# A change to a kernel

A Trainium2 kernel in Tile. Each change is traced through the code before it is run; then its result is given, and at the end why.

## The inputs

From the reference program:

~~~python
D_MODEL = 1024
BATCH = 1
SEQ = 256
DEPTH = 2
F_WIDTH = D_MODEL
F_GROUP_DIM = 128
F_GROUPS = F_WIDTH // F_GROUP_DIM
RET_HEADS = 4
RET_DK = D_MODEL // RET_HEADS
RET_DV = D_MODEL // RET_HEADS
RET_QK = RET_HEADS * RET_DK
RET_V = RET_HEADS * RET_DV
CHUNK = 128
ROPE_BASE = 10000.0
DECAY_OFFSET_FWD = 0.0
DECAY_OFFSET_BWD = 0.5
D_FF = 2816
CONV_WIDTH = 3
N_MOD = 6
EPS = 1e-6
IN_SIZES = (F_WIDTH, RET_QK, RET_QK, RET_V, RET_V, D_MODEL, D_MODEL)
D_IN = F_WIDTH + 2 * RET_QK + 2 * RET_V + 2 * D_MODEL
GRID_W = 64
CTX_LEN = 256
POOL_WINDOWS = (2, 4, 8, 16)
POOL_GROUPS = 4
POOL_GROUP_DIM = D_MODEL // 16
POOL_WIDTH = POOL_GROUPS * POOL_GROUP_DIM
SGU_CHUNK = 128
SGU_HEADS = 4
SGU_HEAD_DIM = D_MODEL // 16
SGU_WIDTH = SGU_HEADS * SGU_HEAD_DIM
NA_HEAD_DIM = 64
NA_HEADS = D_MODEL // 128
NA_WIDTH = NA_HEADS * NA_HEAD_DIM
NA_KH = 8
NA_KW = 16
ROPE_THETA = 10000.0
N_BRANCH = 3
D_FF_2 = 4 * D_MODEL
P_END = POOL_WIDTH
U_END = P_END + SGU_WIDTH
def setup_inputs(seed=0):
    out = dict(first_inputs(seed))
    for name, value in second_inputs(seed + 1).items():
        if name != "x":
            out[name + "_2"] = value
    return out
def setup_inputs(seed=0):
    import zlib
    import numpy as np
    out = dict(_drawn_inputs(seed))
    spreads = {}
    factors = {'norm1_g': 7.263,
     'norm2_g': 5.8,
     'conv_b': 6.13,
     'final_g': 7.514,
     'ctx_2': 21.432,
     'pool_scale_2': 2.693,
     'na_rpb_2': 61.472,
     'c_ctx_2': 8.0,
     'norm1_g_2': 3.673,
     'norm2_g_2': 4.448,
     'sgu_b_2': 5.993}
    for name, (base, spread) in spreads.items():
        noise = np.random.default_rng([zlib.crc32(name.encode()), seed]).standard_normal(out[name].shape)
        drawn = base * np.exp(spread * noise) if base else spread * noise
        out[name] = jnp.asarray(drawn.astype(out[name].dtype))
    for name, factor in factors.items():
        out[name] = (out[name] * factor).astype(out[name].dtype)
    return out
~~~

## The kernel

This version passes the check below. Parts that the changes do not touch are left out, as marked.

~~~python
from contextlib import ExitStack, contextmanager
import numpy as np
import concourse.bass as bass
import concourse.tile as tile
from concourse import mybir
from concourse.masks import make_identity
F32 = mybir.dt.float32
F32R = mybir.dt.float32r
AF = mybir.ActivationFunctionType
ALU = mybir.AluOpType
AX = mybir.AxisListType
D = 1024
T = 256
KT = D // 128
DFF1 = 2816
M1 = DFF1 // 128
# ... lines 17 to 23 left out
N_BLOCKS = (2 * (D * 7 * D + 3 * D * D + D * 2 * DFF1 + DFF1 * D)
            + D * 512 + 2 * (D * 5376 + D * D + D * D + 2 * D * DFF2)) // BLOCK
N_UNITS = N_BLOCKS // 8
ENDS = (2336 // 8, 3336 // 8, N_UNITS)
COLS = {}
# ... lines 29 to 34 left out
ET = mybir.EngineType
PE, ACT, DVE = ET.PE, ET.Activation, ET.DVE
RATES1 = ((0.33, 0.45, 0.5, 0, 0.2, 0.75), (0.55, 0.55, 0.55, 0, 0.42, 0.9))
RATES2 = dict(pooling=0.1, attention=0.25, merge=1.7, out=1.2, ffn=1.9)
STEPS = (0.8, 0.5)
LOW_POOL, SQ_POOL = (1, 3, 5, 7), (3, 4, 5, 6)
class Stream:
    def __init__(self, nc, ws):
        self.nc, self.ws = nc, ws
# ... lines 44 to 77 stand in the diff
        for f in due:
            f()
        self.credit = min(self.credit + self.per_unit, 1.99)
        if self.steps and self.credit >= 1:
            self.credit -= 1
            self.steps.pop(0)()
    def defer(self, units, f):
        self.later.append((self.n // 8 + units, f))
    def flush(self):
        while self.later:
            self.later.sort(key=lambda x: x[0])
            self.later.pop(0)[1]()
        while self.steps:
            self.steps.pop(0)()
    def take(self, name, l, r0, c0, w=1):
        o = self.n % 8
        assert o + w <= 8
        if o == 0:
            self._unit()
        for i in range(w):
            self.req.append((name, l, r0, c0 + 128 * i))
        self.n += w
        s = slice(o * 128, (o + w) * 128)
        return self.hi[:, s], self.lo[:, s]
def build(ctx, tc, a, out):
    nc = tc.nc
    PS = bass.MemoryType.PSUM
    def pool(name, bufs=1, space=None, c=ctx):
        kw = {} if space is None else {"space": space}
        return c.enter_context(tc.tile_pool(name=name, bufs=bufs, reuse_waits="tile", **kw))
    gl = pool("gl")
    rawa = pool("rawa", 2)
    wa = pool("wa", 2)
    modp = pool("modw", 4)
    cvp = pool("cv", 2)
    smp = pool("sm", 4)
# ... lines 114 to 116 left out
    ps_s = pool("ps_s", 2, PS)
    ps_at = pool("ps_at", 2, PS)
    st = Stream(nc, a["ws"])
    cur = {}
    def tt(tag, name, shape, dt=F32):
        tag = cur["alias"].get(tag, tag)
        return cur["tp"].tile(list(shape), dt, name=name, tag=tag, bufs=cur["bufs"][tag])
# ... lines 124 to 126 left out
    def in_order(*engines):
        traced = nc.cur_bb.bb.instructions
        n = len(traced)
        yield
        last = {}
        for i in traced[n:]:
            if i.engine in engines:
                if i.engine in last:
                    tc.add_manual_dep(i, last[i.engine].name, mybir.DependencyInfo(mybir.DependencyClass.NoSync, mybir.DependencyReason.DATA),
                                      reason="in_order")
                last[i.engine] = i
# ... lines 138 to 141 left out
    def split(src, hi, lo):
        nc.scalar.copy(hi, src)
        nc.vector.tensor_sub(lo, src, hi.bitcast(F32))
    def late_split(src, hi, lo):
        def late():
            nc.scalar.copy(hi, src)
            follow(st.cast)
            nc.vector.tensor_sub(lo, src, hi.bitcast(F32))
            follow(st.sub)
        st.defer(1, late)
# ... lines 152 to 158 left out
    nc.scalar.activation(csil, ck, AF.Tanh, scale=0.5)
    nc.vector.scalar_tensor_tensor(out=csil, in0=csil, scalar=1.0, in1=ck, op0=ALU.add, op1=ALU.mult)
    nc.vector.tensor_scalar(out=cs[:, :, 0], in0=csil, scalar1=0.5, scalar2=None, op0=ALU.mult)
    cvec = {}
    junk = gl.tile([128, D], F32, name="junk")
    def silu(v):
        c, t = cvp.tile([128, D], F32, name="cvec"), modp.tile([128, D], F32, name="mraw")
        nc.sync.dma_start(c, a["cvec"][v])
        nc.scalar.activation(t, c, AF.Tanh, scale=0.5)
        nc.vector.tensor_scalar(out=c, in0=c, scalar1=0.5, scalar2=None, op0=ALU.mult)
        nc.vector.scalar_tensor_tensor(out=c, in0=t, scalar=1.0, in1=c, op0=ALU.add, op1=ALU.mult)
        cvec[v] = c
# ... lines 171 to 179 left out
    def col(name, i, n=1):
        o = COLS[name] + i
        late = o >= COLS["conv_w"]
        o -= COLS["conv_w"] if late else 0
        return cols[late][:, o:o + n]
# ... lines 185 to 189 left out
    traced = nc.cur_bb.bb.instructions
    def follow(prev):
        tc.add_manual_dep(traced[-1], prev.name, mybir.DependencyInfo(mybir.DependencyClass.NoSync, mybir.DependencyReason.DATA), reason="pace")
    def gemv_wide(raw):
        ps = ps_at.tile([128, 512], F32, name="at")
        for i in range(KT):
            g = i // 2
            nc.tensor.matmul(ps[32 * g:32 * g + 32, 0:256], cs[:, i, :], raw[:, i, :], start=(i % 2 == 0), stop=(i % 2 == 1))
        part = tt("ro", "part", (128, 256))
        nc.scalar.copy(part, ps[:, 0:256])
        return part
    def columns_wide(k, part):
        c = ps_at.tile([128, 512], F32, name="at")
        for i in range(2):
            nc.tensor.matmul(c[:, i:i + 1], part[:, 128 * i:128 * i + 128], ones, start=True, stop=True)
        for i, p in enumerate((1, 0)):
            nc.vector.tensor_tensor(out=mods[0, 0, p][:, :, k], in0=c[:, i:i + 1], in1=col("ada_b", 8 * p + k), op=ALU.add)
    def gemv(b, l, p, k):
        if l is None:
            return [lambda: None, lambda: silu(k)]
        raw = modp.tile([128, D], F32, name="mraw")
        def load():
            nc.sync.dma_start(raw, a["mw"][((b * 2 + l) * 6 + p) * KT + k])
            follow(st.dma)
        def dot(v):
            nc.vector.tensor_tensor_reduce(out=junk if b and not v else raw, in0=raw, in1=cvec[2 * b if v else b], scale=1.0,
                                           scalar=col("b_mod_2" if b else "ada_b", l * 48 + 8 * p + k), op0=ALU.mult, op1=ALU.add,
                                           accum_out=mods[b, l, p][:, v, k:k + 1])
            follow(st.sub)
# ... lines 219 to 224 left out
    pace = dict(rate=0, credit=0.0)
    flying = []
    def advance():
        for key, steps in flying:
            steps.pop(0)()
        flying[:] = [x for x in flying if x[1]]
    def on_unit(u):
        advance()
        pace["credit"] = min(pace["credit"] + pace["rate"], 3)
        while todo and pace["credit"] >= 1 + (todo[0][0] == 1):
            key = todo.pop(0)
            pace["credit"] -= 1 + (key[0] == 1)
            steps = gemv(*key)
            steps.pop(0)()
            if steps:
                flying.append((key, steps))
    st.on_unit = on_unit
# ... lines 242 to 248 left out
    def fm(reqs, rhs, fresh=False, at=None):
        p = ps_mm.tile([128, 512], F32, name="mm")
        n = rhs[0][0].shape[-1]
        late = []
        for i, (r, (xh, xl)) in enumerate(zip(reqs, rhs)):
# ... lines 254 to 256 left out
            if fresh:
                nc.tensor.matmul(p[:, :n], wh, xh, start=(i == 0), stop=False)
                nc.tensor.matmul(p[:, :n], wl, xh, start=False, stop=False)
                late.append((wh, xl))
            else:
                mm3(p[:, :n], wh, wl, xh, xl, i == 0, i == len(reqs) - 1)
        for i, (wh, xl) in enumerate(late):
            nc.tensor.matmul(p[:, :n], wh, xl, start=False, stop=(i == len(late) - 1))
        return p[:, :n]
    def two(reqs, rhs, put, then=(None, None), fresh=False):
        ws = [[st.take(*r) for r in q] for q in reqs]
        for s, f in zip((slice(0, 256), slice(256, 512)), then):
            part = [(xh[:, s], xl[:, s]) for xh, xl in rhs]
            for i, w in enumerate(ws):
# ... lines 271 to 273 left out
    def tm(name, l, c0, h, tts, fresh=False):
        ps = [ps_mm.tile([128, 2, 256], F32, name="mm") for _ in range(len(tts) // 2)]
        late = []
        for k in range(KT):
            wh, wl = st.take(name, l, 128 * k, c0, 2)
            for j, t in enumerate(tts):
                o = ps[j // 2][:, j % 2, :]
# ... lines 281 to 283 left out
                if fresh:
                    late.append((o, xl, wh, last))
# ... lines 286 to 288 left out
        for o, xl, wh, last in late:
            nc.tensor.matmul(o, xl, wh, start=False, stop=last)
        return ps
    def tms(name, l, c0, h, pre, fms):
        ps = [ps_mm.tile([128, 2, 256], F32, name="mm") for _ in range(4)]
        pf = [ps_s.tile([128, 2, 256], F32, name="sc") for _ in fms]
        ws, wf = {}, {}
        def lows(c, k):
            for t in range(2):
                nc.tensor.matmul(ps[c][:, t, :], h(k, slice(t * 128, t * 128 + 128))[1], ws[c, k][0], start=False, stop=(k == KT - 1 and t == 1))
# ... lines 299 to 301 left out
        def take(k, parts=(0, 1)):
            for c in range(4 if 0 in parts else 0):
                ws[c, k] = st.take(name, l, 128 * k, c0 + 256 * c, 2)
            for i, f in enumerate(fms if 1 in parts else ()):
                for j in range(2):
                    wf[i, j, k] = st.take(name, l, 128 * k, f + 128 * j)
        pre(-1, -1, take)
        for c in range(4):
            for t in range(2):
                nc.tensor.matmul(ps[c][:, t, :], h(0, slice(t * 128, t * 128 + 128))[0], ws[c, 0][0], start=(t == 0), stop=False)
        for k in range(KT):
            for c in range(4):
                pre(k, c, take)
                wh, wl = ws[c, k]
                for t in range(2):
                    xh = h(k, slice(t * 128, t * 128 + 128))[0]
                    if k:
                        nc.tensor.matmul(ps[c][:, t, :], xh, wh, start=False, stop=False)
                    nc.tensor.matmul(ps[c][:, t, :], xh, wl, start=False, stop=False)
# ... lines 321 to 329 left out
        return ps, pf
    def sq_sums(xs, scale=None, tag="sq", meanwhile=None, run=True):
        acc = tt(tag, "acc", (128, 256))
        parts = [acc]
        for k, x in enumerate(xs):
            sq = acc if k == 0 else tt(tag, "sq", (128, 256))
            kw = {} if scale is None else dict(scale=scale[:, k:k + 1])
            if k == KT - 1 and scale is None:
# ... lines 338 to 340 left out
            if 0 < k < KT - 1:
                (nc.gpsimd if k in SQ_POOL else nc.vector).tensor_tensor(out=acc, in0=acc, in1=sq, op=ALU.add)
            elif k:
                parts.append(sq)
        if meanwhile:
            meanwhile()
        sums = lambda: token_sums(parts)
        return sums() if run else sums
    def token_sums(parts):
        ps = ps_s.tile([128, 512], F32, name="sc")
        for i, p in enumerate(parts):
            for t in range(2):
                nc.tensor.matmul(ps[:, t:t + 1], p[:, 128 * t:128 * t + 128], ones[:, 0:1],
                                 start=(i == 0 and t == 0), stop=(i == len(parts) - 1 and t == 1))
        return ps[:, 0:2]
    def rsqrt_cols(v):
        m = smp.tile([128, 2], F32, name="rs_v")
        r = smp.tile([128, 2], F32, name="rs_r")
        nc.scalar.activation(m, v, AF.Identity, scale=1.0 / D, bias=epsc)
        nc.gpsimd.tensor_tensor(out=r, in0=m, in1=mhalf, op=ALU.pow)
        return r
    def to_rows(r):
        bc = ps_at.tile([128, 512], F32, name="at")
# ... lines 364 to 366 left out
    def gain(sc, g):
        A = smp.tile([128, KT], F32, name="nA")
        nc.vector.scalar_tensor_tensor(out=A, in0=sc, scalar=1.0, in1=g, op0=ALU.add, op1=ALU.mult)
        return A
    def modulation(xs, A, bc, sh, dst):
# ... lines 372 to 375 left out
        def step(k):
            if k < KT:
                u = us[k] = tt(tags[k % len(tags)], "nu", (128, 256))
                nc.vector.scalar_tensor_tensor(out=u, in0=xs[k], scalar=A[:, k:k + 1], in1=bc, op0=ALU.mult, op1=ALU.mult)
                nc.scalar.activation(dst(k)[0], u, AF.Identity, bias=sh[:, k:k + 1])
            if k >= lag:
                k -= lag
                hi, lo = dst(k)
                if k in low_pool:
                    nc.scalar.activation(us[k], us[k], AF.Identity, bias=sh[:, k:k + 1])
                    nc.gpsimd.tensor_tensor(out=lo, in0=us[k], in1=hi.bitcast(F32), op=ALU.subtract)
                else:
                    nc.vector.scalar_tensor_tensor(out=lo, in0=us[k], scalar=sh[:, k:k + 1], in1=hi.bitcast(F32), op0=ALU.add, op1=ALU.subtract)
        return [lambda k=k: step(k) for k in range(KT + lag)]
    def norm_mod(xs, g, sc, sh, dst):
        A = gain(sc, g)
        return modulation(xs, A, to_rows(rsqrt_cols(sq_sums(xs))), sh, dst)
    class Ahead:
        def __init__(self, tags, xs, A, n=1, squares=False):
            self.A, self.xs = A, xs
            self.parts = [] if squares else None
            self.y = [v[:, i] for v in [tt(t, "y", (128, n, 2, 258), F32R) for t in tags] for i in range(n)]
            self.n = 0
        def upto(self, n):
            for k in range(self.n, n):
                if self.parts is not None:
                    self.square(k)
                hi, lo, A = self.y[k][:, 0, 0:256], self.y[k][:, 1, 0:256], self.A[:, k:k + 1]
                nc.scalar.activation(hi, self.xs[k], AF.Copy, scale=A)
                nc.vector.scalar_tensor_tensor(out=lo, in0=self.xs[k], scalar=A, in1=hi.bitcast(F32), op0=ALU.mult, op1=ALU.subtract)
            self.n = n
        def square(self, k):
# ... lines 408 to 412 left out
            if 0 < k < KT - 1:
                nc.vector.tensor_add(self.parts[0], self.parts[0], sq)
            else:
                self.parts.append(sq)
        def shift(self, sh):
            self.sh = sh
            for k, y in enumerate(self.y):
                v = sh[:, k:k + 1].broadcast_to((128, 2))
                nc.gpsimd.tensor_copy(y[:, 0, 256:258], v)
# ... lines 422 to 428 stand in the diff
                ats = [{4: lambda: box.append(sums())}, {1: lambda: self.rows(box[0])}, {}]
                ps = [self.product(r, at) for r, at in zip(reqs, ats)]
                steps = self.steps(dst)
                run(steps[:1])
                out = [self.finish(ps[0])]
# ... lines 434 to 452 stand in the diff
        def steps(self, dst):
            return modulation(self.xs, self.A, self.bc, self.sh, dst)
        def finish(self, p, to=None, func=AF.Identity, scale=1.0):
            s = smp.tile([128, 1], F32, name="shw")
            nc.vector.tensor_scalar(out=s, in0=p[:, 256:257], scalar1=scale, scalar2=None, op0=ALU.mult)
            t = tt("r", "t", (128, 256))
            nc.vector.tensor_mul(t, p[:, 0:256], self.bc)
            to = t if to is None else to
            nc.scalar.activation(to, t, func, bias=s, scale=scale)
            return to
    def run(steps):
        for f in steps:
            f()
# ... lines 466 to 469 left out
    def rstd_col(var, mul=1.0):
        v = smp.tile([128, 1], F32, name="rc_v")
        r = smp.tile([128, 1], F32, name="rc_r")
        nc.vector.tensor_scalar(out=v, in0=var, scalar1=EPS, scalar2=mul, op0=ALU.add, op1=ALU.mult)
# ... lines 474 to 478 left out
    with ExitStack() as c1:
        rawb, wb = pool("raw1", 2, c=c1), pool("w1", 1, c=c1)
        st.pools([rawa, rawa, rawb, rawb], [wa, wa, wb])
        k1 = pool("k1", c=c1)
        cur.update(tp=pool("t1", 1, c=c1), bufs=dict(
            A=2, B=2, C=1, kv=2, vh=2, vl=2, qh=2, ql=2, sg=2, dm=1, sm=1, yn=1, r=4, ro=2, gt=4, go=2, nu=3), alias=dict(sq="r", sqb="gt"), nus=["nu"] * 3 + ["go"] * 2 + ["gt"] * 3)
# ... lines 485 to 487 left out
        wide = [("A", 0), ("A", 1), ("B", 0), ("B", 1), ("kv", 0), ("kv", 1), ("C", 0)]
        def startup(dst):
            A = smp.tile([128, KT], F32, name="nA")
            g, sc, sh = col("norm1_g", 0, 8), mods[0, 0, 1][:, 0, :], mods[0, 0, 0][:, 0, :]
            parts = {}
            box = []
            def load(k):
                raw = tt(wide[k][0], "mraw8", (128, KT, 256)) if k < 7 else gp.tile([128, KT, 256], F32, name="mraw8", tag="g")
                for i in range(0, KT, 4 if k == 0 else KT):
                    n = slice(i, i + (4 if k == 0 else KT))
                    nc.sync.dma_start(raw[:, n], a["mw0"][k][:, n])
                return raw
            def gains(k):
                columns_wide(k, parts.pop(k))
                nc.vector.scalar_tensor_tensor(out=A[:, k:k + 1], in0=sc[:, k:k + 1], scalar=1.0, in1=g[:, k:k + 1], op0=ALU.add, op1=ALU.mult)
            def mod(k, between=None):
                u = tt("nu", "nu", (128, 256))
                nc.vector.scalar_tensor_tensor(out=u, in0=x[:, k, :], scalar=A[:, k:k + 1], in1=box[0], op0=ALU.mult, op1=ALU.mult)
                hi, lo = dst(k)
                if between:
                    between()
                nc.scalar.activation(hi, u, AF.Identity, bias=sh[:, k:k + 1])
                return lambda: nc.vector.scalar_tensor_tensor(out=lo, in0=u, scalar=sh[:, k:k + 1], in1=hi.bitcast(F32), op0=ALU.add, op1=ALU.subtract)
            def sums():
                ps = ps_s.tile([128, 512], F32, name="sc")
                parts = []
                for k in range(KT):
# ... lines 515 to 519 left out
                    if k == 0 or k > 5:
                        parts.append(sq)
                    else:
                        nc.vector.tensor_add(parts[0], parts[0], sq)
                for i, sq in enumerate(parts):
                    for t in range(2):
                        nc.tensor.matmul(ps[:, t:t + 1], sq[:, 128 * t:128 * t + 128], ones[:, 0:1],
                                         start=(i == 0 and t == 0), stop=(i == len(parts) - 1 and t == 1))
                return ps[:, 0:2]
            def pre(k, c, take):
                if c < 0:
                    raw = load(0)
                    nc.sync.dma_start(cols[0], a["cols"][:, :COLS["conv_w"]])
                    r = rsqrt_cols(sums())
                    parts[0] = gemv_wide(raw)
                    rows = to_rows(r)
                    bc = tt("go", "bc", (128, 256))
                    nc.vector.tensor_copy(bc, rows)
                    box.append(bc)
                    gains(0)
                    lo = mod(0, lambda: take(0, (0,)))
                    lo()
                    take(0, (1,))
                if k == 0 and c == 1:
                    parts[1] = gemv_wide(load(1))
                if c == (0 if k else 3) and 0 <= k < KT - 1:
                    gains(k + 1)
                    lo = mod(k + 1)
                    take(k + 1)
                    lo()
                if c == (2 if k else 4) and 0 <= k < KT - 2:
                    parts[k + 2] = gemv_wide(load(k + 2))
# ... lines 552 to 558 left out
        def load_constants(dep):
            after(rope[:, 0, 0:1], dep)
            nc.scalar.dma_start(rope, a["rope1"])
            for nm, w in (("dft1a", 256), ("dft1b", 256), ("dft2", 256)):
                raw = tt("vh", "dftraw", (128, 512))
                after(raw[:, 0:1], dep)
                nc.scalar.dma_start(raw[:, :w], a[nm])
                dh = k1.tile([128, w], F32R, name=nm + "h")
                dl = k1.tile([128, w], F32R, name=nm + "l")
# ... lines 568 to 573 stand in the diff
            hh, hl = gtile(S8, "hh"), gtile(S8, "hl")
            dst = lambda k: (hh[:, k, :], hl[:, k, :])
            if l == 0:
                pre = startup(dst)
            rhs = [(hh[:, k, :], hl[:, k, :]) for k in range(KT)]
            hk = lambda k, s: (hh[:, k, s], hl[:, k, s])
            win = lambda c0: [("w_in", l, 128 * k, c0) for k in range(KT)]
            def rotary(c0, dst, ps=None):
                p1, p2 = ps or (fm(win(c0), rhs), fm(win(c0 + 128), rhs))
                for j, (ca, cb, op) in enumerate(((cos, sin, ALU.subtract), (sin, cos, ALU.add))):
                    ta = tt("r", "ra", (128, 256))
                    tb = tt("r", "rb", (128, 256))
                    nc.vector.tensor_mul(ta, p1, ca)
                    nc.vector.tensor_mul(tb, p2, cb)
                    o = tt("ro", "ro", (128, 256))
                    nc.vector.tensor_tensor(out=o, in0=ta, in1=tb, op=op)
                    hi, lo = dst(j)
                    split(o, hi, lo)
# ... lines 592 to 600 stand in the diff
            def fourier(g):
                gs = slice(128 * g, 128 * g + 128)
                v = ps_s.tile([128, 512], F32, name="sc")
                for t in range(2):
                    ch, cl = dft["dft1b" if t else "dft1a"]
                    mm3(v[:, :256], Uh[:, t, gs], Ul[:, t, gs], ch, cl, t == 0, t == 1)
                vh = tt("vh", "vh", (128, 512), F32R)[:, :256]
                vl = tt("vl", "vl", (128, 512), F32R)[:, :256]
                split(v[:, :256], vh, vl)
                def second():
                    y = ps_at.tile([128, 512], F32, name="at")
# ... lines 612 to 619 left out
                    nc.vector.tensor_tensor(out=o[:, 1:128], in0=c, in1=sn, op=ALU.add)
                    nc.vector.tensor_tensor(out=o[:, 255:128:-1], in0=c, in1=sn, op=ALU.subtract)
                    split(o, yfh[:, g, :], yfl[:, g, :])
                st.defer(1, second)
            def gate_tanh(p):
                th = tt("gt", "gt", (128, 256))
                nc.scalar.activation(th, p, AF.Tanh, scale=0.5)
                return th
            us, ths = [], []
# ... lines 629 to 635 stand in the diff
                    pace["rate"] = RATES1[l][0]
                    if l == 0:
                        load_constants(mods[0, 0, 0][:, 0, 7:8])
                s = slice(256 * c, 256 * c + 256)
                split(p, Uh[:, :, s], Ul[:, :, s])
                if us and c == 1:
                    ths = [gate_tanh(v[:, j, :]) for v in lg for j in range(2)]
                for g in (2 * c, 2 * c + 1):
                    st.defer(1 + (g * 6 // 7 if us else g % 2), lambda g=g: fourier(g))
            def gated(c0, nm, lead, rr, put, ths=()):
                ths = list(ths)
                def logits(m):
                    ths.append(gate_tanh(fm(win(c0 + 128 * m), rhs)))
# ... lines 649 to 655 left out
            pace["rate"] = RATES1[l][1]
            yr = {}
            def retention(h, kv, qh, ql, box):
                kh, kl, vh_, vl_ = (kv[:, i] for i in range(4))
                dm = tt("dm", "dm", (128, 512))
                nc.scalar.dma_start(dm, a["dmask"][h])
                sps = ps_s.tile([128, 512], F32, name="sc")
                for jt in range(2):
                    for d in range(2):
                        js = slice(128 * jt, 128 * jt + 128)
                        mm3(sps[:, 256 * jt:256 * jt + 256], kh[:, d, js], kl[:, d, js], qh[:, d, :], ql[:, d, :], d == 0, d == 1)
                sm = tt("sm", "sm", (128, 512))
                nc.vector.tensor_mul(sm, sps, dm)
                sh_ = tt("vh", "vh", (128, 512), F32R)
                sl_ = tt("vl", "vl", (128, 512), F32R)
                split(sm, sh_, sl_)
                def second():
                    y = ps_at.tile([128, 2, 256], F32, name="at")
# ... lines 674 to 678 left out
                    for it in range(2):
# ... lines 680 to 686 left out
                        nc.scalar.activation(yn[:, it, :], y[:, it, :], AF.Identity, scale=r, bias=nm)
                    nc.vector.tensor_mul(yn, yn, box["sg"])
                    def third():
                        tps = ps_at.tile([128, 2, 256], F32, name="at")
# ... lines 691 to 694 left out
                            yr.update(h=tt("A", "yrh", S8, F32R), l=tt("A", "yrl", S8, F32R))
                        split(tps, yr["h"][:, 2 * h:2 * h + 2, :], yr["l"][:, 2 * h:2 * h + 2, :])
                    st.defer(4, third)
                st.defer(2, second)
            def head(h):
                kv = kv0 if l and h == 0 else tt("kv", "kv", (128, 4, 2, 256), F32R)
                qh = tt("qh", "qh", (128, 2, T), F32R)
# ... lines 702 to 708 stand in the diff
                split(p, kv[:, 2], kv[:, 3])
                p, = tm("w_in", l, 4 * D + 256 * h, hk, (0, 1))
                sg = tt("sg", "sg", (128, 2, 256))
                nc.scalar.activation(sg, p, AF.Tanh, scale=0.5)
                nc.vector.scalar_tensor_tensor(out=sg, in0=sg, scalar=1.0, in1=p, op0=ALU.add, op1=ALU.mult)
                box["sg"] = sg
            head(0)
            if l == 0:
                head(1)
            gf = tt("C", "gf", S8)
            gated(5 * D, "w_fourier", 4, [(yfh[:, k, :], yfl[:, k, :]) for k in range(KT)],
                  lambda m, th, pb: nc.vector.scalar_tensor_tensor(out=gf[:, m, :], in0=th, scalar=1.0, in1=pb, op0=ALU.add, op1=ALU.mult), ths)
            for h in range(1 if l else 2, 4):
                head(h)
            pace["rate"] = RATES1[l][2]
            mh, ml = tt("B", "mh", S8, F32R), tt("B", "ml", S8, F32R)
            def put(m, th, pb):
                o = tt("go", "go", (128, 256))
# ... lines 727 to 732 stand in the diff
            h2, l2 = gtile(S8, "hh"), gtile(S8, "hl")
            y.shift(need(0, l, 3)[:, 0, :])
            up = lambda i: [("ffn_up", l, 128 * k, 128 * i) for k in range(KT)]
            pace["rate"] = RATES1[l][3]
            def residual_out(m):
                p = fm([("w_out", l, 128 * k, 128 * m) for k in range(KT)], [(mh[:, k, :], ml[:, k, :]) for k in range(KT)])
                nc.vector.scalar_tensor_tensor(out=x[:, m, :], in0=p, scalar=g1[:, m:m + 1], in1=x[:, m, :], op0=ALU.mult, op1=ALU.add)
# ... lines 740 to 753 stand in the diff
                    p = first.pop(0) if first else fm(up(i), rhs2, fresh=m == 1)
                    w = lambda t: col("conv_w", (l * 3 + t) * 44 + i)
                    zz = tt("r", "z", (128, 256))
                    nc.scalar.activation(zz, p, AF.Identity, scale=w(1), bias=col("conv_b", l * 44 + i))
                    nc.vector.scalar_tensor_tensor(out=zz[:, 1:], in0=p[:, :-1], scalar=w(0), in1=zz[:, 1:], op0=ALU.mult, op1=ALU.add)
                    nc.vector.scalar_tensor_tensor(out=zz[:, :-1], in0=p[:, 1:], scalar=w(2), in1=zz[:, :-1], op0=ALU.mult, op1=ALU.add)
                    z.append(zz)
# ... lines 761 to 772 stand in the diff
                cx = tt("C", "cx", S8)
                nc.scalar.dma_start(cx, a["ctx"])
                def context_sums():
                    box = sq_sums(tiles(cx))
                    st.defer(2, lambda: context_mod(to_rows(rsqrt_cols(box))))
                def context_mod(rows):
                    sc, sh = need(1, 0, 1)[:, 1, :], need(1, 0, 0)[:, 1, :]
# ... lines 780 to 788 stand in the diff
                    y.upto(m + 1)
            st.flush()
        closing = sq_sums(tiles(x)), sq_sums(tiles(x), col("final_g", 0, 8), "sqb")
    swap = [i ^ 1 for i in range(32)]
    gate_w = lambda l, i, m: [("w_in_2", l, 128 * k, 2304 + 1024 * i + 128 * m) for k in range(KT)]
    early = []
    eg = pool("eg")
    for l in range(2):
        with ExitStack() as c2:
# ... lines 798 to 801 left out
            if both:
                st.pools([rawa], [wa])
            else:
                rawb, wb = pool("raw3", 2, c=c2), pool("w3", 1, c=c2)
                st.pools([rawa, rawa, rawb, rawb], [wa, wa, wb], 4)
            st.per_unit = STEPS[l]
# ... lines 808 to 827 left out
            def values(hf, tts, vv=None):
                vv = tt("vv", "vv", (128, 4, 4, 2, 64), F32R) if vv is None else vv
                for i, p in zip(tts[::2], tm("w_in_2", l, 1792 + 256 * hf, hcol, tts)):
                    split(p.rearrange("p t (h d) -> p t h d", d=64), vv[:, i:i + 2, :, 0, :], vv[:, i:i + 2, :, 1, :])
                return vv
            if both:
# ... lines 834 to 836 left out
                A = gain(sc[:, 0, :], g)
# ... lines 838 to 840 left out
                r1 = rsqrt_cols(s1)
# ... lines 842 to 844 left out
                r2 = rsqrt_cols(v2)
                nc.vector.tensor_mul(r2, r2, r1)
                pace["rate"] = 0
                row1, row2 = to_rows(r1), to_rows(r2)
                vvs = [values(hf, (2, 3)) for hf in range(2)]
                run(modulation(tiles(x), Af, row2, sh[:, 0, :], lambda k: hcol(k, slice(0, 256))))
                def close(k0):
                    for k in range(k0, k0 + 4):
                        nc.vector.scalar_tensor_tensor(out=x[:, k, :], in0=x[:, k, :], scalar=fg[:, k:k + 1], in1=row1, op0=ALU.mult, op1=ALU.mult)
                for i in range(2):
                    st.defer(3 + i, lambda i=i: close(4 * i))
            rhs = [hcol(k, slice(0, N)) for k in range(KT)]
            rhsf = [hcol(k, slice(0, 512)) for k in range(KT)]
            win = lambda c0: [("w_in_2", l, 128 * k, c0) for k in range(KT)]
            def gate(i, m):
                pg = fm(gate_w(l, i, m), rhs)
                th = tt("gt", "gt", (128, N))
                nc.scalar.activation(th, pg, AF.Tanh, scale=0.5)
                return th
            pace["rate"] = RATES2["pooling"]
            po = tt("po", "po", (128, 2, 2, N), F32R)
            def pool_out(j, pdr):
                pp = ps_at.tile([128, 512], F32, name="at")
# ... lines 868 to 870 left out
                nc.scalar.activation(po[:, 0, j, :], pp[:, :N], AF.Copy, scale=scl)
                nc.vector.scalar_tensor_tensor(out=po[:, 1, j, :], in0=pp[:, :N], scalar=scl, in1=po[:, 0, j, :].bitcast(F32),
                                               op0=ALU.mult, op1=ALU.subtract)
            for j in range(2):
                p = fm(win(128 * j), rhs, fresh=both and j == 0)
# ... lines 876 to 879 left out
                add = lambda o, i0, i1: nc.vector.tensor_tensor(out=o, in0=i0, in1=i1, op=ALU.add)
                add(s2[:, :, 1:271], pb[:, :, 0:270], pb[:, :, 1:271])
                add(s4[:, :, 2:270], s2[:, :, 1:269], s2[:, :, 3:271])
                if j == 1:
                    add(s2[:, :, 4:268], s4[:, :, 2:266], s4[:, :, 6:270])
                    add(s4[:, :, 8:264], s2[:, :, 4:260], s2[:, :, 12:268])
# ... lines 886 to 893 left out
                st.defer(2, lambda j=j, pdr=pdr: pool_out(j, pdr))
            u = tt("kk", "u", (128, 2, 512))
            for j in range(2):
                p = fm(win(256 + 128 * j), rhs)
                nc.scalar.copy(u[:, j, :N], p)
            so = tt("so", "so", (128, 2, 2, N), F32R)
            def sgu(t, vnh, vnl):
                mx = ps_s.tile([128, 2, 256], F32, name="sc")
# ... lines 902 to 905 left out
                for hf in range(2):
                    r = slice(64 * hf, 64 * hf + 64)
                    nc.vector.tensor_tensor(out=mt[r], in0=mx[r, :, 128 * hf:128 * hf + 128], in1=sgb[r], op=ALU.add)
# ... lines 909 to 911 left out
            for t, p in enumerate([v[:, i, :] for v in tm("w_in_2", l, 512, hcol, range(nt)) for i in range(2)]):
# ... lines 913 to 921 left out
                st.defer(1 + t // 2, lambda t=t, v=vnh: sgu(t, v[:, 0], v[:, 1]))
# ... lines 923 to 932 left out
            def scaled_split(src, hi, lo):
                nc.scalar.activation(hi, src, AF.Copy, scale=0.125)
                nc.vector.scalar_tensor_tensor(out=lo, in0=src, scalar=0.125, in1=hi.bitcast(F32), op0=ALU.mult, op1=ALU.subtract)
# ... lines 936 to 946 left out
            def attend(j, vv, kk, qq):
                rows = [slice(64 * e, 64 * e + 64) for e in range(2)]
                kh, kl, qh, ql = kk[:, 0], kk[:, 1], qq[:, 0], qq[:, 1]
                box = {}
                def scores(ps, qs, ks):
# ... lines 952 to 977 left out
                        t = ps_at.tile([128, 4, 128], F32, name="at")
# ... lines 979 to 982 left out
                    o = ps_at.tile([128, 2, 256], F32, name="at")
# ... lines 984 to 1009 left out
                        t = ps_at.tile([128, 2, 256], F32, name="at")
# ... lines 1011 to 1052 left out
            at = lambda v, m: v[m // 4][:, m % 4, :]
# ... lines 1054 to 1110 left out
            def context_norm(g, sc, sh, dst, ahead, mid):
                sums = sq_sums(hc, run=False)
                box = []
                ps = [ahead[0]({4: lambda: box.append(sums())})]
                rows = to_rows(rsqrt_cols(box[0]))
                steps = modulation(hc, gain(sc[:, 1, :], g), rows, sh[:, 1, :], lambda k: dst(k, slice(256, 512)))
# ... lines 1117 to 1126 left out
            A = gain(sc[:, 0, :], g)
# ... lines 1128 to 1136 left out
            if both:
                ws = [[st.take(*r) for r in ff1(m)] for m in range(2)]
                first = context_norm(g, sc, sh, fcol, [lambda at=None, w=w: y.product(w, at) for w in ws], left)
                first = [y.finish(p) for p in first]
            else:
                first = y.run([ff1(m) for m in range(3)], lambda k: fcol(k, lat))
# ... lines 1143 to 1148 left out
            for q in range(4):
# ... lines 1150 to 1170 left out
                else:
                    if both:
# ... lines 1173 to 1177 left out
                        ps = context_norm(g, sc, sh, hcol, [lambda at=None, r=gate_w(1, i, m): y.product(r, at) for m, i in ((0, 0), (0, 1), (1, 0))], left)
# ... lines 1179 to 1189 left out
def _constants():
# ... lines 1191 to 1197 left out
    dm = np.zeros((4, T, T), f8)
# ... lines 1199 to 1201 left out
        dm[h] = np.where(d >= 0, gf ** np.maximum(d, 0), gb ** np.maximum(-d, 0)) / 16.0
# ... lines 1203 to 1213 left out
    for g, wd in enumerate((2, 4, 8, 16)):
        lo = np.clip(t - wd // 2, 0, T)
        hi = np.clip(t + wd - wd // 2, 0, T)
# ... lines 1217 to 1219 left out
def _layout(inp):
    f4 = np.float32
    A = {k: np.asarray(v) for k, v in inp.items()}
# ... lines 1223 to 1259 left out
def _pack(req, A):
    ws = np.empty((N_UNITS, 128, 8, 128), np.float32)
# ... lines 1262 to 1266 left out
def make(inputs):
    import concourse.bacc as bacc
    arrays, A = _layout(inputs)
    nc = bacc.Bacc("TRN2", target_bir_lowering=False, num_devices=1, dynamic_dma_scratch_size=1024)
    aps = {k: nc.dram_tensor("in_" + k, v.shape, mybir.dt.from_np(v.dtype), kind="ExternalInput").ap() for k, v in arrays.items()}
    aps["ws"] = nc.dram_tensor("in_ws", (N_UNITS, 128, 1024), F32, kind="ExternalInput").ap()
# ... lines 1273 to 1286 left out
~~~

## The check

Each version is built for the chip and then run in the instruction-level simulator with its race detector on. The run must end, and the outputs must be finite and agree with the reference within bounds. A version can fail by a data race, a semaphore race, a deadlock, NaN or inf, wrong values, a read of memory that it has not written, or a refusal by the build. The simulator fills memory that was never written with NaN and refuses most reads of bytes that still belong to an earlier tile. Tile gives a tile its slot at its first write; tiles of one tag take their slots in the order in which the code first writes them, while other ready work may be reordered; a deadlock over slots is found when the kernel is built. The race detector takes semaphore waits and drains, with what follows from them, as order. Queue order serves between TensorE's matmuls and transposes, except in the row-tile case below; on another engine it does not order a compute instruction's write after an earlier compute instruction's read, whatever the distance. It also counts as data races, when nothing orders them, two engines on one PSUM bank and 32-partition quadrant, reads included; two matmuls from different row tiles of one tiling mode into one bank and quadrant; and two Pool instructions in which different Q7 cores both read or both write the same 16 partitions, the cores being counted from each operand's start partition. A wait on an engine's compute instruction covers its earlier compute instructions. Most reads of SBUF or PSUM bytes last written under another tensor's name are refused, padding included.

## Change 1, to the kernel above

~~~diff
--- before.py
+++ after.py
@@ -44,34 +44,55 @@
         self.n = 0
         self.req = []
         self.units = {}
-        self.ahead = False
+        self.ahead = 0
         self.later = []
         self.steps = []
         self.per_unit = self.credit = 1
     def pools(self, raws, ws, first=0):
         self.raws, self.wps = raws, ws
         self.u0 = -(-self.n // 8) + first
-    def _load(self, u):
-        i = max(0, u - self.u0)
-        raw = self.raws[i % len(self.raws)].tile([128, 1024], F32, name="wraw")
+        self.apart = 0
+    def _load(self, u, parts=None, raw=None):
         traced = self.nc.cur_bb.bb.instructions
+        if parts is None:
+            i = max(0, u - self.u0 - self.apart)
+            raw = self.raws[i % len(self.raws)].tile([128, 1024], F32, name="wraw")
+            wp = self.wps[i % len(self.wps)]
+            hi = wp.tile([128, 1024], F32R, name="whi")
+            lo = wp.tile([128, 1024], F32R, name="wlo")
+        else:
+            self.apart += 1
+            hi, lo = parts[:, 0], parts[:, 1]
         self.nc.sync.dma_start(raw, self.ws[u])
         self.dma = traced[-1]
-        wp = self.wps[i % len(self.wps)]
-        hi = wp.tile([128, 1024], F32R, name="whi")
-        lo = wp.tile([128, 1024], F32R, name="wlo")
         self.nc.scalar.copy(hi, raw)
         self.cast = traced[-1]
-        self.nc.vector.tensor_sub(lo, raw, hi.bitcast(F32))
-        self.sub = traced[-1]
         self.units[u] = hi, lo
+        if parts is None:
+            def low():
+                self.nc.vector.tensor_sub(lo, raw, hi.bitcast(F32))
+                self.sub = traced[-1]
+        else:
+            def low():
+                self.nc.scalar.activation(lo, hi.bitcast(F32), AF.Copy, scale=-1.0)
+                self.nc.gpsimd.dma_start(lo, self.ws[u], accum_op=ALU.add)
+        return low
+    def fetch(self):
+        u = self.unit + 1
+        while u in self.units:
+            u += 1
+        assert u not in ENDS
+        return self._load(u)
     def _unit(self):
-        u = self.n // 8
+        u = self.unit = self.n // 8
         if u not in self.units:
-            self._load(u)
+            self._load(u)()
         self.hi, self.lo = self.units.pop(u)
-        if self.ahead and u + 1 not in ENDS:
-            self._load(u + 1)
+        for v in range(u + 1, u + 1 + self.ahead):
+            if v in ENDS:
+                break
+            if v not in self.units:
+                self._load(v)()
         self.on_unit(u)
         due = [f for d, f in self.later if d <= u]
         self.later = [x for x in self.later if x[0] > u]
@@ -422,7 +443,7 @@
                 nc.gpsimd.tensor_tensor(out=y[:, 1, 256:258], in0=v, in1=y[:, 0, 256:258].bitcast(F32), op=ALU.subtract)
         def product(self, req, at=None):
             return fm(req, [(y[:, 0, :], y[:, 1, :]) for y in self.y], at=at)
-        def run(self, reqs, dst):
+        def run(self, reqs, dst, to=None):
             if self.parts is None:
                 sums = sq_sums(self.xs, run=False)
                 box = []
@@ -434,19 +455,32 @@
                 run(steps[1:])
                 return out + [self.finish(p) for p in ps[1:]]
             box = []
-            ats = [{4: lambda: box.append(rsqrt_cols(token_sums(self.parts)))}, {1: lambda: self.rows(box[0], True)}, {}]
-            ps = [self.product(r, at) for r, at in zip(reqs[:2], ats)]
+            def factors():
+                box.append(rsqrt_cols(token_sums(self.parts)))
+                st.fetch()()
+            ps = [self.product(reqs[0], {3: factors}), self.product(reqs[1], {1: lambda: self.rows(box[0], True)})]
+            near = st.unit + 2 not in st.units
+            low = [st.fetch()]
             steps = self.steps(dst)
-            run(steps[:1])
-            out = [self.finish(ps[0])]
-            run(steps[1:KT - 1])
-            ps += [self.product(r) for r in reqs[2:]]
+            run(steps[:2])
+            to = to or [None] * len(reqs)
+            out = [self.finish(ps[0], to[0])]
+            run(steps[2:4])
+            if near:
+                low.pop()()
+            run(steps[4:KT - 1])
+            for r in reqs[2:]:
+                if near:
+                    low.append(st.fetch())
+                ps.append(self.product(r))
             run(steps[KT - 1:KT])
-            out.append(self.finish(ps[1]))
+            out.append(self.finish(ps[1], to[1]))
             run(steps[KT:KT + 2])
-            out += [self.finish(p) for p in ps[2:]]
+            if near:
+                low.pop(0)()
             run(steps[KT + 2:])
-            return out
+            run(low)
+            return out + [self.finish(p, t) for p, t in zip(ps[2:], to[2:])]
         def rows(self, r, factors=False):
             self.bc = tt("ro", "bc", (128, 256))
             nc.scalar.copy(self.bc, to_rows(r if factors else rsqrt_cols(r)))
@@ -568,6 +602,8 @@
                 split(raw[:, :w], dh, dl)
                 dft[nm] = (dh, dl)
         cos, sin = rope[:, 0, :], rope[:, 1, :]
+        def aside():
+            return [v[:, j] for v in [tt(t, "ah", (128, 2, 256)) for t in ("dm", "sm")] for j in range(2)]
         def ahead1(b, l, p, g):
             return Ahead(["qh", "qh", "ql", "ql", "vh", "vh", "vl", "vl"], tiles(x), gain(need(b, l, p)[:, 0, :], col(g, 8 * l, 8)), squares=True)
         for l in range(2):
@@ -592,9 +628,10 @@
             if l:
                 pace["rate"] = 0
                 y.shift(need(0, l, 0)[:, 0, :])
-                keys = y.run([win(2 * D), win(2 * D + 128)], dst)
+                first = y.run([win(c + 128 * j) for c in (2 * D, D) for j in range(2)], dst, aside())
+                pinned.close()
                 kv0 = tt("kv", "kv", (128, 4, 2, 256), F32R)
-                rotary(None, lambda j: (kv0[:, 0, j, :], kv0[:, 1, j, :]), keys)
+                rotary(None, lambda j: (kv0[:, 0, j, :], kv0[:, 1, j, :]), first[:2])
             pace["rate"] = 0
             Uh, Ul = tt("A", "Uh", (128, 2, D), F32R), tt("A", "Ul", (128, 2, D), F32R)
             yfh, yfl = tt("B", "yfh", S8, F32R), tt("B", "yfl", S8, F32R)
@@ -629,7 +666,7 @@
             if l == 0:
                 with in_order(PE, ACT, DVE):
                     us, lg = tms("w_in", l, 0, hk, pre, (5 * D, 5 * D + 256))
-                st.ahead = True
+                st.ahead = 1
             for c in range(4):
                 p = us[c] if us else tm("w_in", l, 256 * c, hk, (0, 1), fresh=c == 0)[0]
                 if c == 0:
@@ -702,7 +739,7 @@
                 ql = tt("ql", "ql", (128, 2, T), F32R)
                 if not l or h:
                     rotary(2 * D + 256 * h, lambda j: (kv[:, 0, j, :], kv[:, 1, j, :]))
-                rotary(D + 256 * h, lambda j: (qh[:, j, :], ql[:, j, :]))
+                rotary(D + 256 * h, lambda j: (qh[:, j, :], ql[:, j, :]), first[2:] if l and h == 0 else None)
                 box = {}
                 st.defer(2, lambda h=h, kv=kv, qh=qh, ql=ql, box=box: retention(h, kv, qh, ql, box))
                 p, = tm("w_in", l, 3 * D + 256 * h, hk, (0, 1))
@@ -727,6 +764,16 @@
                 nc.vector.scalar_tensor_tensor(out=o, in0=th, scalar=1.0, in1=pb, op0=ALU.add, op1=ALU.mult)
                 nc.vector.tensor_add(o, o, gf[:, m, :])
                 split(o, mh[:, m, :], ml[:, m, :])
+            def early_unit(i, tag):
+                newest = st.cast
+                low = st._load((2336 * l // 2 + 640) // 8 + i, tt(tag, "wx", (128, 2, 1024), F32R), modp.tile([128, D], F32, name="mraw"))
+                follow(newest)
+                def late():
+                    newest = st.cast
+                    neg = len(traced)
+                    low()
+                    tc.add_manual_dep(traced[neg], newest.name, mybir.DependencyInfo(mybir.DependencyClass.NoSync, mybir.DependencyReason.DATA), reason="pace")
+                st.defer(1, late)
             gated(6 * D, "w_ret", 4, [(yr["h"][:, k, :], yr["l"][:, k, :]) for k in range(KT)], put)
             g1 = half(need(0, l, 2)[:, 0, :])
             y = ahead1(0, l, 4, "norm2_g")
@@ -740,14 +787,18 @@
                 y.upto(m + 1)
             for m in range(KT - 1):
                 residual_out(m)
+                if m in (0, 2, 4):
+                    early_unit(m // 2, "C" if m == 4 else "kv")
+            st.fetch()()
             pace["rate"] = 0
             with in_order(PE, ACT, DVE):
                 residual_out(KT - 1)
-                first = y.run([up(0), up(M1), up(1)], lambda k: (h2[:, k, :], l2[:, k, :]))
+                first = y.run([up(0), up(M1), up(1)], lambda k: (h2[:, k, :], l2[:, k, :]), aside())
             rhs2 = [(h2[:, k, :], l2[:, k, :]) for k in range(KT)]
             hid = []
+            st.ahead = 2
             for m in range(M1):
-                pace["rate"] = RATES1[l][4] if m else 0
+                pace["rate"] = RATES1[l][4] if m > 2 else 0
                 z = []
                 for ab in range(2):
                     i = ab * M1 + m
@@ -761,12 +812,13 @@
                 ga = tt("ro", "ga", (128, 256))
                 nc.scalar.activation(ga, z[0], AF.Gelu)
                 if m % 8 == 0:
-                    tg = ("kv", "A", "B")[m // 8]
+                    tg = ("A", "kv", "B")[m // 8]
                     fh, fl = tt(tg, "fh", S8, F32R), tt(tg, "fl", S8, F32R)
                 o = tt("go", "gb", (128, 256))
                 nc.vector.tensor_mul(o, ga, z[1])
                 (late_split if m < M1 - 1 else split)(o, fh[:, m % 8, :], fl[:, m % 8, :])
                 hid.append((fh[:, m % 8, :], fl[:, m % 8, :]))
+            st.ahead = 1
             g2 = need(0, l, 5)[:, 0, :]
             if l == 1:
                 hq = [(gtile((128, 4, 512), "hh"), gtile((128, 4, 512), "hl")) for _ in range(2)]
@@ -780,9 +832,13 @@
                     run(modulation(tiles(cx), gain(sc, col("norm1_g_2", 0, 8)), rows, sh, lambda k: hcol(k, slice(256, 512))))
                 st.defer(13, context_sums)
             for m in range(KT):
-                pace["rate"] = RATES1[l][5] if m < 7 else 0
+                pace["rate"] = RATES1[l][5] if m < (7 if l else 6) else 0
                 if l == 0 and m == 5:
                     y = ahead1(0, 1, 1, "norm1_g")
+                if l == 0 and m == KT - 1:
+                    st.fetch()()
+                    pinned = ExitStack()
+                    pinned.enter_context(in_order(PE, ACT, DVE))
                 p = fm([("ffn_down", l, 128 * k, 128 * m) for k in range(M1)], hid)
                 nc.vector.scalar_tensor_tensor(out=x[:, m, :], in0=p, scalar=g2[:, m:m + 1], in1=x[:, m, :], op0=ALU.mult, op1=ALU.add)
                 if l == 0 and m >= 5:
~~~

### Trace

1. Hunks in order.
 - `Stream`: `ahead` becomes a count. `_load` returns `low`, skews its pool index by `apart`, and has a `parts` form whose low half is an ACT negation plus an accumulating Pool DMA. `fetch` loads the next absent unit.
 - `Ahead.run`: added fetches, later low halves, optional destinations `to`.
 - `aside`: two `ah` tiles on tags `dm` and `sm`, 2 KiB each.
 - Layer 1 opens with four products; `pinned.close()` follows; head 0 rotates `first[2:]`.
 - `early_unit`: units into tags `kv`, `kv`, `C`, with staging from `modp`.
 - Up loop: `ahead` is 2, rates change, and tags `A`, `kv`, `B` hold `hid`.
 - Down loop: a fetch and an opened `in_order` at m = 7 of layer 0.

2. Unit numbers. Per layer: w_in 56·8 = 448 blocks, w_fourier 64, w_ret 64, w_out 64, giving 640; ffn_up 44·8 = 352; ffn_down 22·8 = 176; total 1168. `(2336 * l // 2 + 640) // 8` is 80 for l = 0 and 1808/8 = 226 for l = 1. Those are `up(0)`, `up(M1)`, `up(1)`, one unit each. `req` is filled by `take` in trace order, so moving the q products earlier also moves their recorded requests.

3. Does `apart` make two live units collide? Weight slots: `[wa, wa, wb]`, wa two buffers, wb one. Layer 0, u0 = 0: m=0 takes 72 and loads 73 (i=73, wa), then early 80. m=1 loads 74 with i=73, wa, replacing 72, already read. m=2 loads 75, i=74, wb; early 81. m=3 loads 76, again i=74, wb: it must wait for the reads of 75, which are traced after it. Can that wait become a circle? The matmuls on 75 need only 75, `mh`, `ml` and a PSUM slot that DVE evacuates; none follows cast 76, and `in_order` is not open at m=3. It costs overlap only.
 m=4 loads 77 (i=75, wa), early 82; m=5 loads 78 (i=75, wa); m=6 loads 79 (i=76, wa, replacing 77, read at m=5). `st.fetch()()` skips 79 to 82 and loads 83, i=80, wb, replacing 76. That is read.

4. Layer 1, apart starting at 3: 219 i=216 wa, 220 i=216 wa, 221 i=217 wa (replaces 219, read), 222 i=217 wa (replaces 220), 223 i=218 wb, 224 i=218 wb (waits for m=5's reads, unpinned), 225 i=219 wa. The fetch takes 229, i=223, wa, replacing 222. The same argument holds.

5. The pinned ranges are where such a wait could be fatal. Layer 0 `run`: at block 3 of unit 80 `factors` fetches 84 (i=81, wa, replacing 78). After unit 81, `near` tests 83, which is present, so false. The next fetch is 85 (i=82, wa, replacing 79, whose reads are traced in `residual_out(KT - 1)`). Each replaced unit has its last reader earlier in trace order. Layer 1: 230 goes to wb (224, read), 231 to wa (225, read at m=7). No backward wait.

6. Down loop of layer 0, m=7 begins at block 154, inside unit 143. `fetch` gives 145, replacing 142, before the pin. Unit 145 loads 146 (i=143, wb) over 143, read earlier in the pinned order. `run`: unit 146 loads 147 over 144; `factors` loads 148 over 145; after 147 `near` is true (149 absent); fetch 149 (i=146, wb) over 146, just read. Its low half comes after `steps[2:4]`, before product 3 reads it as unit 149. Then 150 over 147, product on 148; 151 over 148, product on 149. `low.pop(0)()` serves 150 and `run(low)` 151: wlo first writes stay in tile order. Every low half precedes its consumer.

7. Raw staging: 146 i%4=3 rawb, 147 rawa, 148 rawa, 149 rawb, 150 rawb, 151 rawa. 150 needs 146's raw, already subtracted; 151 needs 147's, likewise.

8. Up loop with `ahead` 2: 83, 84, 85 are resident; taking 84 loads 86 into 83's slot, and taking u loads u+2 over u−1. Three slots suffice. The deferred `late_split` follows the cast of u+2, which waits on reads of u−1; those reads do not need the deferred split. At unit 123 units 124 and 125 are loaded, and `ahead` returns to 1 without a gap.

9. Tags. `kv`: the two wx tiles (8 KiB, equal to kv's) replace heads 2 and 3. Their retention is deferred by a few units and 16 units of `gated(6 * D...)` pass. `C`: gf was last read in `put`, needed for `mh`. `fh`, `fl` first take `A`, where yr was last read by w_ret; at m=8 `kv`, after units 80 and 81 are read; at m=16 `B`. Had `kv` stayed first, m=0 would have needed the slots of units 80 and 81. No growth of space.

10. `aside`: dm and sm are one-buffer tags. `to` has four entries; three products use three and the fourth half is never read. Layer 1: k reads the dm tile, q the sm tile in `head(0)`; the first retention is deferred 2 after that, so its `dm` and `sm` writes come after these readers in trace order. `finish` uses `self.bc` (tag `ro`) for all four before `run` returns, hence before rotary takes `ro`.

11. PSUM: `tms` holds four `mm` tiles at once, and `run` finishes ps[0] before products 3 and 4, so at most three are held. The sums use ps_s and the rows ps_at.

12. The new low half: ACT writes lo = −hi, then `nc.gpsimd.dma_start(lo, self.ws[u], accum_op=ALU.add)`. Engine: the Trainium skill's DMA page gives accumulate and cast to the GpSimd queue only, and says a float32r destination always casts, so the queue is right; whether both combine in one transfer it does not say. The same page warns that an accumulate beside another access of its bytes loses data. Here the ACT write precedes it and the matmuls follow it on the same tile, which Tile orders by semaphores; each element is named once. Value: raw − hi, the same as `tensor_sub`. The descriptors are 128 rows of 4 KiB, 8 rows per engine, small even with a scratch of 1024. Does it finish before use? It is deferred to units 74, 76, 78, and traced before 80 is taken in `y.run`.

13. `follow(newest)` acts on `traced[-1]`, the early cast; `traced[neg]` is the negation. Both point to earlier-traced casts (75, 77, 79 in layer 0), so no cycle. The staging tile `mraw` is `[128, D]` F32 with one reader.

14. ENDS are 292, 417 and the number of units. Phase 1 fetches reach 231 at most; `ahead` breaks at 292. Whether the second phase's `Ahead` takes the squares branch is left out; `pools` resets `apart`.

15. Forecast: no order or slot fault appears in the printed lines. The riskiest access is the accumulating DMA into the float32r half of wx, ordered by tile tracking between the negation and the matmuls. What remains is a builder objection to that transfer, or a slot circle in unseen lines. A pass is expected.

Verdict before the run: it passes the check (chance of passing: 77 in 100).

### Result

The version passed the check. It also gave the right result on a Trainium2 chip.

## Why change 1 passed

A near version deadlocked:

~~~text
DeadlockException: Deadlock detected!
Tile cvec_9247 (needed by I-9249, InstDMACopy from kernel.py::185) is waiting for a slot of tag 'cvec' (without tag= or offset=, a tile's tag is its name) of pool 'cv' (bufs=2); all of that tag's slots are held by cvec_8594, cvec_974.
Tile dm_7991 (needed by I-7992, InstDMACopy from kernel.py::693) is waiting for a slot of tag 'dm' (without tag= or offset=, a tile's tag is its name) of pool 't1' (bufs=1); all of that tag's slots are held by dm_7048.
Tile ra_6501 (needed by I-6503, InstTensorTensor from kernel.py::617) is waiting for a slot of tag 'r' of pool 't1' (bufs=4); all of that tag's slots are held by t_6393, t_6478, t_6492, t_6497.
[cut]
~~~

From that version to this one (the hunks that bear on the fault; 9 others are left out):

~~~diff
--- before.py
+++ after.py
@@ -442,5 +444,5 @@
         def product(self, req, at=None):
             return fm(req, [(y[:, 0, :], y[:, 1, :]) for y in self.y], at=at)
-        def run(self, reqs, dst):
+        def run(self, reqs, dst, to=None):
             if self.parts is None:
                 sums = sq_sums(self.xs, run=False)
@@ -462,5 +464,6 @@
             steps = self.steps(dst)
             run(steps[:2])
-            out = [self.finish(ps[0])]
+            to = to or [None] * len(reqs)
+            out = [self.finish(ps[0], to[0])]
             run(steps[2:4])
             if near:
@@ -472,5 +475,5 @@
                 ps.append(self.product(r))
             run(steps[KT - 1:KT])
-            out.append(self.finish(ps[1]))
+            out.append(self.finish(ps[1], to[1]))
             run(steps[KT:KT + 2])
             if near:
@@ -478,5 +481,5 @@
             run(steps[KT + 2:])
             run(low)
-            return out + [self.finish(p) for p in ps[2:]]
+            return out + [self.finish(p, t) for p, t in zip(ps[2:], to[2:])]
         def rows(self, r, factors=False):
             self.bc = tt("ro", "bc", (128, 256))
@@ -600,4 +603,6 @@
                 dft[nm] = (dh, dl)
         cos, sin = rope[:, 0, :], rope[:, 1, :]
+        def aside():
+            return [v[:, j] for v in [tt(t, "ah", (128, 2, 256)) for t in ("dm", "sm")] for j in range(2)]
         def ahead1(b, l, p, g):
             return Ahead(["qh", "qh", "ql", "ql", "vh", "vh", "vl", "vl"], tiles(x), gain(need(b, l, p)[:, 0, :], col(g, 8 * l, 8)), squares=True)
@@ -624,5 +629,5 @@
                 pace["rate"] = 0
                 y.shift(need(0, l, 0)[:, 0, :])
-                first = y.run([win(c + 128 * j) for c in (2 * D, D) for j in range(2)], dst)
+                first = y.run([win(c + 128 * j) for c in (2 * D, D) for j in range(2)], dst, aside())
                 pinned.close()
                 kv0 = tt("kv", "kv", (128, 4, 2, 256), F32R)
~~~

The tight place is tag `r`, which has four slots. `finish` takes a `t` from it for each product, and layer 1 now makes four products before `rotary` asks for `ra` and `rb` of the same tag.

In the near version `run` had no `to`, so `to = t if to is None else to` returned the four `t` tiles themselves. `rotary` on `first[:2]` must write `ra` before it has read the first product, and the last two products wait longer still, for `head(0)`. No slot can come free. The message names exactly this: `ra_6501` waits while `t_6393`, `t_6478`, `t_6492` and `t_6497` hold all four slots. The `dm` and `cvec` waits also printed are likely consequences, since the message is cut.

This version passes `aside()`. Each result goes to a half of an `ah` tile in `dm` or `sm`, so each `t` is dead after its activation and `r` is free for `ra`. The keys lie in `dm` and the queries in `sm`. `head(0)` reads the queries before the deferred `retention`, the next user of both one-slot tags, is traced. The old code returned two `t` tiles, which left two slots for `ra` and `rb`.

The deciding rule is in the code and the message: a tile that still has a reader keeps its slot, and tag `r` has four.

The trace in hindsight. The forecast was right. Step 10 came nearest: it placed the four results in `dm` and `sm` and showed their readers come before `retention`. It never counted tag `r`, so the reason those destinations exist was missed. Step 13 is false in "Both point to earlier-traced casts (75, 77, 79 in layer 0)": `follow(newest)` points to casts 73, 75 and 77, and only the late edge to 75, 77 and 79. The recounted slot chains of steps 3 to 8 hold. The result settles step 15's doubts about the accumulating DMA into float32r, on the simulator and on the chip, and about a slot circle in unseen lines. Step 14 left the second phase's branch to left-out lines.

To carry over. When a helper that returns pool tiles is called for more results before the first is consumed, count those live tiles plus the consumer's own temporaries against the tag's slots. Where results are moved to other tags, check that their last reader comes before the next tile of those tags.
